# A change to a kernel

A Trainium2 kernel in Tile for eight cores. Each change is traced through the code before it is run; then its result is given, and at the end why.

## The inputs

From the reference program:

~~~python
D_MODEL = 1024
BATCH = 1
SEQ = 1024
DEPTH = 2
GRID_W = 64
CTX_LEN = 256
N_FOURIER_GROUPS = 4
FOURIER_GROUP_DIM = D_MODEL // 8
FOURIER_WIDTH = N_FOURIER_GROUPS * FOURIER_GROUP_DIM
N_SGU_HEADS = 4
SGU_HEAD_DIM = D_MODEL // 8
SGU_WIDTH = N_SGU_HEADS * SGU_HEAD_DIM
CHUNK = 128
EVEN_IN_WIDTH = FOURIER_WIDTH + 2 * SGU_WIDTH
EVEN_OUT_WIDTH = FOURIER_WIDTH + SGU_WIDTH
NA_HEADS = 16
NA_HEAD_DIM = D_MODEL // NA_HEADS
WIN_H = 8
WIN_W = 16
D_FF = 2816
CONV_W = 3
N_MOD = 6
EPS = 1e-6
NEG_INF = -1e30
N_EVEN = (DEPTH + 1) // 2
N_ODD = DEPTH // 2
kernel_name = "hybrid_fourier_sgu_natten_dit"
_drawn_inputs = setup_float32
def setup_float32(seed: int = 0) -> dict:
    key = jax.random.key(0)
    ks = jax.random.split(key, 24)
    nrm = jax.random.normal
    D = D_MODEL
    return {
        "x": nrm(ks[0], (BATCH, SEQ, D), jnp.float32),
        "c": nrm(ks[1], (BATCH, D), jnp.float32),
        "ctx": nrm(ks[2], (BATCH, CTX_LEN, D), jnp.float32),
        "c_ctx": nrm(ks[3], (D,), jnp.float32),
        "norm1_g": 1.0 + 0.1 * nrm(ks[4], (DEPTH, D), jnp.float32),
        "norm2_g": 1.0 + 0.1 * nrm(ks[5], (DEPTH, D), jnp.float32),
        "ada_w": 0.5 * D ** -0.5 * nrm(ks[6], (DEPTH, D, N_MOD * D), jnp.float32),
        "ada_b": 0.02 * nrm(ks[7], (DEPTH, N_MOD * D), jnp.float32),
        "even_w_in": D ** -0.5 * nrm(ks[8], (N_EVEN, D, EVEN_IN_WIDTH), jnp.float32),
        "even_w_s": CHUNK ** -0.5 * nrm(ks[9], (N_EVEN, N_SGU_HEADS, CHUNK, CHUNK), jnp.float32),
        "even_b_s": 1.0 + 0.1 * nrm(ks[10], (N_EVEN, N_SGU_HEADS, CHUNK), jnp.float32),
        "even_w_out": EVEN_OUT_WIDTH ** -0.5 * nrm(ks[11], (N_EVEN, EVEN_OUT_WIDTH, D), jnp.float32),
        "odd_w_qkv": D ** -0.5 * nrm(ks[12], (N_ODD, D, 3 * D), jnp.float32),
        "odd_q_g": 1.0 + 0.1 * nrm(ks[13], (N_ODD, NA_HEAD_DIM), jnp.float32),
        "odd_k_g": 1.0 + 0.1 * nrm(ks[14], (N_ODD, NA_HEAD_DIM), jnp.float32),
        "odd_rpb": 0.1 * nrm(ks[15], (N_ODD, NA_HEADS, 2 * WIN_H - 1, 2 * WIN_W - 1), jnp.float32),
        "odd_w_o": D ** -0.5 * nrm(ks[16], (N_ODD, D, D), jnp.float32),
        "ffn_w_up": D ** -0.5 * nrm(ks[17], (DEPTH, D, 2 * D_FF), jnp.float32),
        "ffn_conv_w": CONV_W ** -0.5 * nrm(ks[18], (DEPTH, CONV_W, D_FF), jnp.float32),
        "ffn_conv_b": 0.02 * nrm(ks[19], (DEPTH, D_FF), jnp.float32),
        "ffn_w_down": D_FF ** -0.5 * nrm(ks[20], (DEPTH, D_FF, D), jnp.float32),
    }
def setup_float32(seed=0):
    import zlib
    import numpy as np
    out = dict(_drawn_inputs(seed))
    spreads = {}
    factors = {'ctx': 2.769,
     'even_b_s': 3.456,
     'odd_q_g': 8.0,
     'odd_k_g': 8.0,
     'odd_rpb': 29.066,
     'ffn_conv_b': 8.0}
    for name, (base, spread) in spreads.items():
        noise = np.random.default_rng([zlib.crc32(name.encode()), seed]).standard_normal(out[name].shape)
        drawn = base * np.exp(spread * noise) if base else spread * noise
        out[name] = __import__('jax').numpy.asarray(drawn.astype(out[name].dtype))
    for name, factor in factors.items():
        out[name] = (out[name] * factor).astype(out[name].dtype)
    return out
def setup_inputs():
    return {k: jnp.asarray(v).astype(jnp.bfloat16) for k, v in setup_float32(0).items()}
~~~

## The kernel

This version passes the check below. Parts that the changes do not touch are left out, as marked.

~~~python
import math
from contextlib import ExitStack
import ml_dtypes
import numpy as np
import concourse.bass as bass
from concourse import mybir
from concourse.kernels.custom_comms.operand import DstId, remote_transfer
from concourse.libnrt import (
    PhysicalAddress,
    get_dma_mask_from_physical,
    logical_to_physical_core_id,
)
BF = mybir.dt.bfloat16
# ... lines 14 to 31 left out
OFFB = [0, 8, 24, 32]
ROW0 = [0, 4]
def host_tables():
    bf = ml_dtypes.bfloat16
    t = {}
    t["ident"] = np.eye(128, dtype=np.float32).astype(bf)
    a = np.arange(128)
    ang = 2 * np.pi * np.outer(a, a) / 128
    t["cs128"] = (np.concatenate([np.cos(ang), np.sin(ang)], 1) / math.sqrt(128)).astype(bf)
# ... lines 41 to 43 left out
    t["dftl"] = full.transpose(0, 2, 1, 3, 4).reshape(2, 128, 4 * 2 * 512).astype(bf).copy()
# ... lines 45 to 47 left out
    t["dftc"] = np.stack([np.cos(ang) / 16.0, -np.sin(ang) / 16.0], 1).reshape(2, 128, 512).astype(bf).copy()
# ... lines 49 to 83 left out
    t["nmask"] = nm.reshape(8, 128, 384).transpose(1, 0, 2).astype(bf).copy()
# ... lines 85 to 87 left out
def kernel(tc, ins, outs):
    nc = tc.nc
    T = {k: nc.inline_tensor(v, name="tbl_" + k) for k, v in host_tables().items()}
    with (
# ... lines 92 to 94 left out
        tc.tile_pool(name="dr", bufs=1, space=bass.MemoryType.DRAM) as dr,
    ):
        with tc.manual_schedule(engines={mybir.EngineType.Activation}):
            body(tc, nc, ins, outs, T, sb, wk, pp, dr)
def body(tc, nc, ins, outs, T, sb, wk, pp, dr):
    def big(name):
        return pp.tile([128, 1024], F32, name=name, tag="big", bufs=3)
    def sm(name, dt=F32):
        return pp.tile([128, 512 if dt == F32 else 1024], dt, name=name, tag="sm", bufs=2)
    cur = [None]
    def tl(shape, dt, name, **kw):
        return cur[0].tile(shape, dt, name=name, **kw)
    def tp(shape, dt, name, **kw):
        return sb.tile(shape, dt, name=name, **kw)
    def after(inst, gate, sync=True):
        if gate is not None:
            c = mybir.DependencyClass.Sync if sync else mybir.DependencyClass.NoSync
            tc.add_manual_dep(inst.ins, gate.ins.name, mybir.DependencyInfo(c, mybir.DependencyReason.DATA), reason="order of loads")
        return inst
    spm = ExitStack()
    spm.enter_context(tc.manual_schedule(engines={mybir.EngineType.SP}))
    mm = nc.tensor.matmul
    pid = nc.sync.partition_id()
    par = pid % 2
    pr = pid // 2
    vpar = nc.vector.partition_id() % 2
    hown0 = tp([128, 8, 166], BF, "hown0", tag="hown")
    hpar0 = tp([128, 8, 166], BF, "hpar0", tag="hpar0")
    rv0 = tp([128, 2, 164], F32, "rv0")
    rs0 = tp([128, 8, 162], BF, "rs0")
    xT = tp([128, 8, 164], F32, "xT", tag="xT")
# ... lines 126 to 138 stand in the diff
    v2 = tl([66, 128], BF, "v2")
    vb = tl([97, 128], BF, "vb")
    ident = tp([128, 128], BF, "ident")
    nc.scalar.dma_start(out=vC[0:8, :], in_=ins["c"][0].rearrange("(k p) -> k p", p=128))
    nc.scalar.dma_start(out=vC[8:16, :], in_=ins["c_ctx"][:].rearrange("(k p) -> k p", p=128))
    nc.scalar.dma_start(out=ident[:], in_=T["ident"][:, :])
    def load_ada(i, gate=None):
        src = ins["ada_w"][i].rearrange("(k p) n -> p k n", p=128)
        ts = tp([128, 8, 256], BF, f"adas{i}", tag="adas")
        tr = tp([128, 8, 512], BF, f"adar{i}", tag="adar")
        def do_s(gate=None):
            after(nc.sync.dma_start(out=ts[:], in_=src[:, :, bass.ds(pid * 256, 256)]), gate)
        def do_r(gate=None):
            for h in range(2):
                after(nc.sync.dma_start(out=tr[:, 4 * h:4 * h + 4, :], in_=src[:, 4 * h:4 * h + 4, bass.ds(pid * 512 + 2048, 512)]), gate)
        return (ts, tr), do_s, do_r
    adaw = [None, None]
    adaw[0], do_s, do_r = load_ada(0)
    do_s()
    xhf = tl([128, 5, 1024], BF, "xhf", tag="xhf")
    for i in range(4):
        nc.sync.dma_start(out=xhf[:, i, :], in_=ins["x"][0][bass.ds(par * 512 + i * 128, 128), :])
# ... lines 161 to 164 left out
    def load_sq(name, src, ks, t=None, gate=None):
# ... lines 166 to 168 left out
        for k in ks:
            after(nc.sync.dma_start(out=t[:, k:k + 2, :], in_=s[:, k:k + 2, :]), gate)
        return t
    def wup_tile(i, j0):
        pool, tag, bufs = (sb, "wupa", 2) if j0 < 4 else (wupb[0], "wupb", 4)
        return pool.tile([128, 8, 2, 256], BF, name=f"wup{i}_{j0}", tag=tag, bufs=bufs)
    def load_up(i, j0, gate=None):
# ... lines 176 to 178 left out
        for gv in range(2):
            after(nc.sync.dma_start(out=t[:, :, gv, 0:n], in_=s[:, :, bass.ds(par * 1408 + gv * 2816 + j0 * 128, n)]), gate)
# ... lines 181 to 189 left out
    mhalf = tp([128, 5], F32, "mhalf")
    nc.gpsimd.memset(mhalf[:], -0.5)
    epst = tp([128, 1], F32, "epst")
    nc.gpsimd.memset(epst[:], EPS)
    front = ExitStack()
    front.enter_context(tc.manual_schedule(engines={mybir.EngineType.PE, mybir.EngineType.DVE}))
# ... lines 196 to 198 left out
    pC = sm("pC", BF)
    nc.scalar.preload_act_table_set("silu_and_others")
    nc.tensor.transpose(pC[:, 0:16], vC[:], ident[0:16, 0:16])
# ... lines 202 to 204 left out
    cctx = ExitStack()
    cc = cctx.enter_context(tc.collective(replica_groups=G8, shared_outs=[b[:] for b in shared], sems=9))
    sems = list(cc.sems)
    def pair_send(sem, dst, src):
        for arm in tc.SwitchCoreId([mybir.EngineType.Pool], n=128):
# ... lines 210 to 219 left out
    def exch(dst, src):
        sem = sems.pop()
        pair_send(sem, dst, src)
        cc.wait_inc(sem, 16, acquire=[dst])
    def bcast(dst, src):
        sem = sems.pop()
        inc = cc.remote_dma_broadcast_einops(dst, src, remote_sem=sem, repeat="R p f -> S p R f")
        return cc.wait_inc(sem, inc, acquire=[dst])
    def a2a(dst, src):
        sem = sems.pop()
        inc = cc.remote_dma_broadcast_einops(dst, src, remote_sem=sem, rearrange="R p S f -> S p R f")
        return cc.wait_inc(sem, inc, acquire=[dst])
    mods = [tp([128, 2, 48], F32, f"mod{i}") for i in range(2)]
    As = [[tp([128, 2, 8], F32, f"A{i}_{n}") for n in range(2)] for i in range(2)]
    def warm(p, t, n):
        for _ in range(n):
            mm(p[:, 0:512], lhsT=ones[:], rhs=t[:, 0, 0:512] if t.shape[2] >= 512 else t[:, 0:2, :].rearrange("p a b -> p (a b)"), start=True, stop=True)
    def ada_mm(i, part, mloc, o):
        nm, base = (2, 0) if part == 0 else (4, 2)
        p = sm(f"pada{i}{part}")
        for m in range(nm):
            for k in range(8):
                mm(p[:, 2 * m:2 * m + 2], lhsT=adaw[i][part][:, k, m * 128:(m + 1) * 128], rhs=svec[:, k, :], start=(k == 0), stop=(k == 7))
        return nc.scalar.copy(mloc[:, o:o + nm, :], p[:, 0:2 * nm].rearrange("p (m v) -> p m v", v=2))
    def ada_put(i, part, e):
        nm, base = (2, 0) if part == 0 else (4, 16)
        b = vec0[:, 32 + 48 * i + base:32 + 48 * i + base + 8 * nm].rearrange("p (r m) -> p r m", r=8)
        for v in range(2):
            o = mods[i][:, v, base:base + 8 * nm].rearrange("p (r m) -> p r m", r=8)
            nc.vector.tensor_tensor(o, e.rearrange("p r (m v) -> p r m v", v=2)[:, :, :, v], b, op=ALU.add)
    def ada_A(i, n):
        a = As[i][n]
        sc = mods[i][:, :, 8 + 24 * n:16 + 24 * n]
        g = vec0[:, 16 * n + 8 * i:8 + 16 * n + 8 * i]
        nc.vector.tensor_scalar(a[:], sc, 1.0, None, op0=ALU.add)
        return nc.vector.tensor_tensor(a[:], a[:], g.unsqueeze(1).to_broadcast([128, 2, 8]), op=ALU.mult)
# ... lines 256 to 260 left out
    mls_done = ada_mm(0, 0, mls, 0)
    bcast(e0s[:], mls[:].rearrange("p m v -> p (m v)"))
    after(nc.sync.dma_start(out=xhf[:, 4, :], in_=ins["ctx"][0][bass.ds(par * 128, 128), :]), mls_done)
    win = tl([128, 8, 3, 128], BF, "win")
    wsrc = ins["even_w_in"][0].rearrange("(k p) n -> p k n", p=128)
    for i in (2, 0, 1):
        nc.sync.dma_start(out=win[:, :, i, :], in_=wsrc[:, :, bass.ds(pr * 128 + i * 512, 128)])
    cs128 = tl([128, 256], BF, "cs128")
    nc.sync.dma_start(out=cs128[:], in_=T["cs128"][:, :])
# ... lines 270 to 272 left out
    for i in range(2):
        nc.sync.dma_start(out=dftl[:, 2 * i:2 * i + 2], in_=T["dftl"][bass.ds(par, 1), :, i * 2048:(i + 1) * 2048].rearrange("a p (c b n) -> (a p) c b n", b=2, c=2))
    dftc = tl([128, 2, 256], BF, "dftc")
    nc.sync.dma_start(out=dftc[:], in_=T["dftc"][bass.ds(par, 1), :, :].rearrange("a p (b n) -> (a p) b n", b=2))
    ws = tl([128, 128], BF, "ws")
    nc.sync.dma_start(out=ws[:], in_=ins["even_w_s"][0][0])
    masks = tp([128, 24], F32, "masks")
    nc.sync.dma_start(out=masks[:], in_=T["masks"][bass.ds(pid, 1), :, :].rearrange("a p n -> (a p) n"))
# ... lines 281 to 286 left out
    wout = load_sq("wout", ins["even_w_out"][0], (4, 6))
    xo = tl([128, 1024], BF, "xo")
    nc.sync.dma_start(out=xo[:], in_=ins["x"][0][bass.ds(pid * 128, 128), :])
    xc = tl([36, 1024], BF, "xc")
    for r0, src in ((0, ins["ctx"][0][bass.ds((pid * 32 + 255) % 256, 1), :]), (1, ins["ctx"][0][bass.ds(pid * 32, 32), :]), (33, ins["ctx"][0][bass.ds((pid * 32 + 32) % 256, 1), :]),
                    (34, ins["x"][0][bass.ds((pid * 128 + 1023) % 1024, 1), :]), (35, ins["x"][0][bass.ds((pid * 128 + 128) % 1024, 1), :])):
# ... lines 293 to 295 left out
    junk = [wk.tile([128, 1024], BF, name="junk", tag="qrr") for _ in range(2)]
    def rows_pow(a, b):
        nc.gpsimd.tensor_scalar(rst[:, a:b], ss[:, a:b], EPS, None, op0=ALU.add)
        nc.gpsimd.tensor_tensor(rst[:, a:b], rst[:, a:b], mhalf[:, a:b], op=ALU.pow)
    def row_sq(i):
        nc.scalar.activation(junk[i % 2][:], xhf[:, i, :], AF.Square, scale=1.0 / 32, accum_out=ss[:, i:i + 1])
    hT = tl([128, 8, 640], BF, "hT")
    A0 = As[0]
    ptx = {}
    def x_trans(i):
        p = ptx[i] = sm("ptx", BF)
        for k in range(8):
            nc.tensor.transpose(p[:, k * 128:(k + 1) * 128], xhf[:, i, k * 128:(k + 1) * 128], ident[:])
    def x_evac(i):
        p3 = ptx[i][:].rearrange("p (k n) -> p k n", n=128)
        o = hT[:, :, i * 128:(i + 1) * 128]
        if i < 4:
# ... lines 313 to 319 stand in the diff
    for i in range(3):
        x_trans(i)
        x_evac(i)
    pv0 = sm("pv0", BF)
    nc.tensor.transpose(pv0[:, 0:32], v0[:], ident[0:32, 0:32])
    nc.tensor.transpose(pv0[:, 32:129], vb[:], ident[0:97, 0:97])
    nc.vector.tensor_copy(vec0[:], pv0[:, 0:129])
    bscol = vec0[:, 128:129]
    ada_put(0, 0, e0s[:])
    ada_A(0, 0)
    x_trans(3)
    x_evac(3)
    x_trans(4)
    warm(pu, adaw[0][0], 4)
    shc = tl([128, 8, 2], BF, "shc")
    for v in range(2):
        nc.vector.tensor_copy(shc[:, :, v], sh(0, 0, v))
    wsc = tl([128, 8, 3, 128], BF, "wsc")
    def w_scale(i, eng):
        eng.tensor_tensor(wsc[:, :, i, :], win[:, :, i, :], A0[0][:, 0, :].unsqueeze(2).to_broadcast([128, 8, 128]), op=ALU.mult)
    w_scale(2, nc.vector)
    x_evac(4)
    w_scale(1, nc.vector)
    def in_rows(p, i_):
        for i0, i1, w in ((0, 4, wsc), (4, 5, win)):
            for k in range(8):
                for i in range(i0, i1):
                    mm(p[:, i * 128:(i + 1) * 128], lhsT=hT[:, k, i * 128:(i + 1) * 128], rhs=w[:, k, i_, :], start=(k == 0 and i == i0), stop=(k == 7), skip_group_check=True)
    bcol = tl([128, 3, 2], F32, "bcol")
    bfc = tl([128, 2], BF, "bfc")
    dgb = tl([128, 4, 128], BF, "dgb")
    brow = tl([128, 4, 128], F32, "brow")
    def shift_col(i):
        p = sm("pbc")
        for k in range(8):
            mm(p[:, 0:2], lhsT=win[:, k, i, :], rhs=shc[:, k, :], start=(k == 0), stop=(k == 7))
        if i == 0:
            nc.scalar.copy(bfc[:], p[:, 0:2])
        else:
            nc.scalar.copy(bcol[:, i, :], p[:, 0:2])
    def shift_dg(i):
        for v in range(2):
            nc.gpsimd.tensor_scalar(dgb[:, 2 * i - 2 + v, :], ident[:], bcol[:, i, v:v + 1], 1.0, op0=ALU.mult, op1=ALU.mult)
    def shift_row(i):
        p = sm("pbr")
# ... lines 365 to 383 stand in the diff
        for i in range(5):
            nc.vector.scalar_tensor_tensor(ra[:, i, :], p[:, i * 128:(i + 1) * 128], rst[:, i:i + 1], brow[:, 2 * i_ - 2 + (i == 4), :], op0=ALU.mult, op1=ALU.add)
        nc.scalar.activation(o, fs[:, 0:640], AF.Gelu_apprx_tanh)
# ... lines 387 to 414 stand in the diff
        for i in range(i0, i0 + n):
            if i0 == 2:
# ... lines 417 to 455 stand in the diff
    for q in range(2):
# ... lines 457 to 483 stand in the diff
    nc.scalar.copy(xT[:, :, 1:129], p[:].rearrange("p (k n) -> p k n", n=128))
    p = sm("pxc", BF)
    for k in range(8):
        nc.tensor.transpose(p[:, k * 36:(k + 1) * 36], xc[:, k * 128:(k + 1) * 128], ident[0:36, 0:36])
    pk_ = p[:, 0:288].rearrange("p (k n) -> p k n", n=36)
    nc.scalar.copy(xT[:, :, 130:164], pk_[:, :, 0:34])
    nc.scalar.copy(xT[:, :, 0:1], pk_[:, :, 34:35])
    nc.scalar.copy(xT[:, :, 129:130], pk_[:, :, 35:36])
    p = sm("pv1", BF)
    nc.tensor.transpose(p[:, 0:24], v1[:, :], ident[0:24, 0:24])
    nc.tensor.transpose(p[:, 32:98], v2[:, :], ident[0:66, 0:66])
    nc.scalar.copy(vec1[:], p[:, 0:24])
# ... lines 496 to 507 stand in the diff
        p = sm("pst" + nm)
        for k in range(8):
            mm(p[:, 0:W], lhsT=ones[:], rhs=sq[:, k, :], start=(k == 0), stop=(k == 7))
        if col:
            for k in range(8):
                mm(p[:, W:W + 1], lhsT=sq[:, k, 0:128], rhs=ones[:, 0:1], start=(k == 0), stop=(k == 7))
            W += 1
        lv = wk.tile([128, 164], F32, name="lv", tag="lv", bufs=1)
        nc.scalar.activation(lv[:, 0:W], p[:, 0:W], AF.Ln, bias=epst[:], scale=1.0 / 1024)
        for dst, a, b in outs_:
            done = nc.scalar.activation(dst, lv[:, a:b], AF.Exp, scale=-0.5)
        return done
    def halo_fix(dst, nsh, k0, k1, cols):
        for c, mc, v in cols:
            nc.vector.scalar_tensor_tensor(dst[:, k0:k1, c], dst[:, k0:k1, c], masks[:, mc:mc + 1], nsh[:, v, mc - 2, k0:k1], op0=ALU.mult, op1=ALU.add)
    def make_nsh(i, nm):
        nsh = tp([128, 2, 2, 8], F32, nm)
        for v in range(2):
            for e in range(2):
                nc.gpsimd.tensor_scalar(nsh[:, v, e, :], sh(i, 1, v), masks[:, 20 + e:21 + e], -1.0, op0=ALU.mult, op1=ALU.mult)
        return nsh
    def proj_res(i, w, a, W, segs, x, h, hp, rv, nsh, cols, nm, nwarm, ks=((0, 1, 2, 3), (4, 5, 6, 7)), between=None):
        nv = len(segs)
        sq = tl([128, 8, W], BF, "sq" + nm, tag="sq")
        for v in range(nv):
            nc.gpsimd.tensor_copy(h[:, :, W + v], sh(i, 1, v))
        P = [sm("py" + nm), sm("py" + nm), big("py" + nm), big("py" + nm)]
        def half(m0, kk):
            p = P[m0 // 2]
            for m in (m0, m0 + 1):
                c = (m - m0) * W
                for k in kk:
                    mm(p[:, c:c + W], lhsT=w[:, k, m * 128:(m + 1) * 128], rhs=a[:, k, :], start=(k == ks[0][0] and m == m0), stop=(k == ks[1][-1]), skip_group_check=True)
        if nwarm:
            warm(big("warm" + nm), w, nwarm)
        for m0 in range(0, 8, 2):
            half(m0, ks[0])
        if between:
# ... lines 546 to 563 stand in the diff
        exch(rv[:, 1, :], rv[:, 0, :])
    seg0 = [(0, 130, 0, 0), (130, 164, 1, 130)]
    x1 = xT
    wup0 = [load_up(0, j0, aT_done) for j0 in (0, 2)]
    adaw[1], ada1_s, ada1_r = load_ada(1)
    zp = tl([30, 128], BF, "zp")
    nc.gpsimd.memset(zp[:], 0.0)
    nc.sync.dma_start(out=zp[:, 48:79], in_=ins["odd_rpb"][0].rearrange("h d c -> (h d) c"))
    z2 = tl([128, 736], BF, "z2")
    nc.gpsimd.memset(z2[:], 0.0)
    scr1 = dr.tile([30, 128], BF, name="scr1")
    nc.sync.dma_start(out=scr1[:], in_=zp[:])
    scr2 = dr.tile([128, 736], BF, name="scr2")
    nc.sync.dma_start(out=scr2[:], in_=z2[:])
    s2 = scr2[:]
    s1_ = scr1[:]
    for h in range(2):
        for B in range(4):
            base = s1_.offset + h * 15 * 128 + 48 + OFFB[B] - 16 * B + 15
# ... lines 583 to 589 stand in the diff
    cctx.close()
    s1a.close()
    wupb = [None]
    s1b = ExitStack()
    wb = ExitStack()
    wupb[0] = wb.enter_context(tc.sbuf_pool(name="wupb", bufs=1, reuse_waits="tile"))
    s2a = wb.enter_context(tc.sbuf_pool(name="s2a", bufs=1, reuse_waits="tile"))
    hall = [s2a.tile([128, 8, 2, 160], BF, name=f"hall{i}", tag=f"hall{i}") for i in range(4)]
    rvall = s2a.tile([128, 8, 161], F32, name="rvall")
    xbr = s2a.tile([128, 8, 16], F32, name="xbr")
    rO = s2a.tile([128, 8, 130], BF, name="rO")
    hpar1 = s2a.tile([128, 8, 131], BF, name="hpar1")
    rv1 = s2a.tile([128, 2, 130], F32, name="rv1")
    rs1 = s2a.tile([128, 1024], BF, name="rs1")
    shared = [e0[1], rs0] + hall + [rvall, xbr, rO, hpar1, rv1]
    cur[0] = s1b.enter_context(tc.sbuf_pool(name="s1b", bufs=1, reuse_waits="tile"))
    def ffn_up(i, W, segs, hown, hpar, rv, wup, act, hook, hook_own=None):
        nv = len(segs)
# ... lines 608 to 610 left out
        nc.vector.tensor_tensor(w3[:], vec2[:, 33 * i:33 * i + 11], vec2[:, 33 * i + 11:33 * i + 22], op=ALU.add)
        nc.vector.tensor_tensor(w3[:], w3[:], vec2[:, 33 * i + 22:33 * i + 33], op=ALU.add)
        def part(j, b):
            h = (hown, hpar)[b]
            p = P[j]
            for gv in range(2):
                o = gv * 512 + b * WW
                for k in range(8):
                    last = mm(p[:, o:o + WW], lhsT=wup[j // 2][:, k, gv, (j % 2) * 128:(j % 2) * 128 + 128], rhs=h[:, k, :], start=(k == 0), stop=(k == 7))
            return last
        pend = []
        def evac(j):
# ... lines 623 to 628 left out
            nc.vector.tensor_scalar(bb[:, 0:nv], p[:, W:WW], w3[:, j:j + 1], cb, op0=ALU.mult, op1=ALU.add)
            nc.vector.tensor_copy(bb[:, 2:2 + nv], p[:, 512 + W:512 + WW])
            T_ = wk.tile([128, 2, W], F32, name="Tt", tag="wA", bufs=3)
            nc.vector.tensor_tensor(T_[:], gp[:, :, 0:W], rv[:], op=ALU.mult)
            t = wk.tile([128, 2, W - 2], F32, name="ct", tag="qrr")
            nc.scalar.mul(t[:], T_[:, :, 0:W - 2], w_[0])
            U = wk.tile([128, 2, W - 2], BF, name="Ut", tag="wC")
            nc.vector.tensor_tensor(U[:], vp[:, :, 1:W - 1], rv[:, :, 1:W - 1], op=ALU.mult)
            nc.vector.scalar_tensor_tensor(t[:], T_[:, :, 1:W - 1], w_[1], t[:], op0=ALU.mult, op1=ALU.add)
            nc.vector.scalar_tensor_tensor(t[:], T_[:, :, 2:W], w_[2], t[:], op0=ALU.mult, op1=ALU.add)
# ... lines 639 to 641 left out
        def fin(j, t, U, bb):
            s = wk.tile([128, 2, W - 2], BF, name="st", tag="wD")
            for a, b, v in segs:
                nc.scalar.activation(s[:, :, a:b], t[:, :, a:b], AF.Silu, bias=bb[:, v:v + 1])
                if j == 10:
                    nc.vector.scalar_tensor_tensor(act[:, j, :, a:b], U[:, :, a:b], bb[:, 2 + v:3 + v], s[:, :, a:b], op0=ALU.add, op1=ALU.mult)
                else:
                    nc.scalar.activation(U[:, :, a:b], U[:, :, a:b], AF.Identity, bias=bb[:, 2 + v:3 + v])
            if j < 10:
                nc.gpsimd.tensor_tensor(act[:, j], U[:], s[:], op=ALU.mult)
# ... lines 652 to 655 left out
        for j in range(11):
            P[j] = big(f"pup{i}")
# ... lines 658 to 668 left out
    bias = tp([128, 2, 8, 384], BF, "bias")
# ... lines 670 to 672 left out
    def build_bias(gate_):
        for h in range(2):
            for R in range(2):
                for B in range(4):
                    base = s2.offset + (h * 4 + B) * 16 * 736 + (11 - 4 * R) * 32
                    src = bass.AP(s2.tensor, base, [[736, 16], [-32, 8], [1, 384]])
                    after(nc.sync.dma_start(out=bias[:, h, R * 4 + B, :], in_=src), gate_)
    def load_masks(gate_):
        after(nc.sync.dma_start(out=sel, in_=T["sel"][:, :].rearrange("p (b e n) -> p b e n", b=4, e=2)), gate_)
        after(nc.sync.dma_start(out=nmask, in_=T["nmask"][:, :, :]), gate_)
    wqkv = tp([128, 8, 3, 128], BF, "wqkv")
    blk = tp([128, 128], BF, "blk")
    def hook_own(j, last):
        if j == 1:
# ... lines 687 to 692 left out
            for i in range(3):
                after(nc.sync.dma_start(out=wqkv[:, :, i, :], in_=s[:, :, bass.ds(pid * 128 + i * 1024, 128)]), last)
# ... lines 695 to 697 left out
    def hook0(j, last):
        if j == 8:
            ada_mm(1, 0, ml1, 0)
            ada_mm(1, 1, ml1, 2)
            bcast(e0[1][:], ml1[:].rearrange("p m v -> p (m v)"))
# ... lines 703 to 708 left out
    cc = cctx.enter_context(tc.collective(replica_groups=G8, shared_outs=[b[:] for b in shared], sems=22))
    sems[:] = list(cc.sems)
    ffn_up(0, 164, [(0, 130, 0), (130, 162, 1)], hown0, hpar0, rv0, wup0, act0, hook0, hook_own)
# ... lines 712 to 718 left out
    nc.gpsimd.tensor_tensor(shd[:], sh(1, 0, 1), sh(1, 0, 0), op=ALU.subtract)
    nc.gpsimd.tensor_copy(shb[:], shd[:].unsqueeze(2).to_broadcast([128, 8, 128]))
# ... lines 721 to 723 left out
    hqt = tp([128, 8, 160], BF, "hq", tag="hpar0")
    hq = [hqt[:, 2 * i:2 * i + 2, :] for i in range(4)]
    sq = tl([128, 8, 162], BF, "sqb", tag="sq")
    A1 = As[1]
    def dn_send(m0):
        f = lambda t: t[:, m0:m0 + 2, :].rearrange("p a b -> p (a b)")
        exch(f(rs0), f(ps0))
    def dn_recv(m0):
        for m in (m0, m0 + 1):
            for s0, s1, v, _ in seg1:
                nc.vector.scalar_tensor_tensor(x2[:, m, s0:s1], rs0[:, m, s0:s1], gate(0, 1, v)[:, m:m + 1], x1[:, m, s0 + 1:s1 + 1], op0=ALU.mult, op1=ALU.add)
            for a, b, v, oa in ((0, 128, 0, 0), (130, 162, 1, 128)):
                nc.scalar.activation(hq[m // 2][:, m % 2, oa:oa + b - a], x2[:, m, a:b], AF.Identity, scale=A1[0][:, v, m:m + 1])
            nc.gpsimd.tensor_tensor(sq[:, m, :], x2[:, m, :], x2[:, m, :], op=ALU.mult)
        i = m0 // 2
        bcast(hall[i][:].rearrange("p r a b -> p r (a b)"), hq[i].rearrange("p a b -> p (a b)"))
    D = {}
    def dn_mm(m0, b, js):
        if (m0, b) not in D:
            D[m0, b] = big("pdn0p") if b else sm("pdn0o")
        p = D[m0, b]
        for m in (m0, m0 + 1):
            c = (m - m0) * 162
            for j in js:
                mm(p[:, c:c + 162], lhsT=wdn0[:, j, m * 128:(m + 1) * 128], rhs=act0[:, j, b, :], start=(j == 0 and m == m0), stop=(j == 10), skip_group_check=True)
        if js[-1] == 10 and b:
            nc.scalar.copy(ps0[:, m0:m0 + 2, :], p[:, 0:324].rearrange("p (m w) -> p m w", m=2))
        elif js[-1] == 10:
            for m in (m0, m0 + 1):
                c = (m - m0) * 162
                for s0, s1, v, _ in seg1:
                    nc.vector.scalar_tensor_tensor(x1[:, m, s0 + 1:s1 + 1], p[:, c + s0:c + s1], gate(0, 1, v)[:, m:m + 1], x1[:, m, s0 + 1:s1 + 1], op0=ALU.mult, op1=ALU.add)
    with tc.manual_schedule(engines={mybir.EngineType.PE}):
        for js in (range(8), range(8, 9)):
            for m0, b in ((0, 1), (0, 0), (2, 1)):
                dn_mm(m0, b, js)
        for m0 in range(0, 8, 2):
            for b in (1, 0):
                dn_mm(m0, b, range(9, 11) if m0 + 1 - b < 2 else range(11))
            dn_send(m0)
            if m0:
                dn_recv(m0 - 2)
    dn_recv(6)
    pb = sm("pb")
    for i in range(2):
        for k in range(8):
            mm(pb[:, 2 * i:2 * i + 2], lhsT=wqkv[:, k, i, :], rhs=sh1[:, k, :], start=(k == 0), stop=(k == 7))
    for k in range(8):
        mm(pb[:, 4:6], lhsT=wqkv[:, k, 2, :], rhs=sh1[:, k, :], start=(k == 0), stop=(k == 7))
    for k in range(8):
        mm(pb[:, 128:256], lhsT=shb[:, k, :], rhs=wqkv[:, k, 2, :], start=(k == 0), stop=(k == 7))
# ... lines 775 to 779 left out
    ordered = ExitStack()
    ordered.enter_context(tc.manual_schedule(engines={mybir.EngineType.PE, mybir.EngineType.DVE}))
    pk, pkc, pq = big("pk"), sm("pkc"), big("pq")
    def qk_mm(k):
        hh = hall[k // 2][:, :, k % 2, :]
        st, sp = (k == 0), (k == 7)
        for a in range(2):
            mm(pk[:, a * 512:(a + 1) * 512], lhsT=wqkv[:, k, 1, :], rhs=hh[:, 4 * a:4 * a + 4, 0:128], start=st, stop=sp)
        mm(pkc[:, 0:256], lhsT=wqkv[:, k, 1, :], rhs=hh[:, :, 128:160], start=st, stop=sp)
        for a in range(2):
            mm(pq[:, a * 512:(a + 1) * 512], lhsT=wqkv[:, k, 0, :], rhs=hh[:, 4 * a:4 * a + 4, 0:128], start=st, stop=sp)
    for k in range(4):
        qk_mm(k)
    st_done = fm_stats(sq, 162, "b", [(rvq[:, 0:128], 0, 128), (rvq[:, 128:161], 130, 163)], col=True)
    rv_sent = bcast(rvall[:], rvq[:])
# ... lines 795 to 797 left out
    bcast(xbr[:], xb[:].rearrange("p k e -> p (k e)"))
    for k in range(4, 8):
        qk_mm(k)
    s1b.close()
    s2_ = ExitStack()
    cur[0] = s2_.enter_context(tc.sbuf_pool(name="s2", bufs=1, reuse_waits="tile"))
# ... lines 804 to 810 left out
    pvv = big("pvv")
    def v_mm(*Rs):
        for R in Rs:
            for k in range(8):
                mm(pvv[:, R * 128:(R + 1) * 128], lhsT=hall[k // 2][:, R, k % 2, 0:128], rhs=wqkv[:, k, 2, :], start=(k == 0), stop=(k == 7))
    Vw = [None] * 4
    def v_win(B):
        Vw[B] = tl([128, 4, 128], BF, f"Vw{B}", tag=f"Vw{B}")
        p = sm("pvw")
        for e in range(2):
            mm(p[:, 0:512], lhsT=sel[:, B, e, :], rhs=vsb[:].rearrange("p (i e) d -> p e i d", e=2)[:, e], start=(e == 0), stop=(e == 1))
        nc.scalar.copy(Vw[B][:].rearrange("p i d -> p (i d)"), p[:, 0:512])
    gq, gk = vec1[:, 22:23], vec1[:, 23:24]
    gqk = tl([128, 1], F32, "gqk")
    nc.vector.scalar_tensor_tensor(gqk[:], gq, 0.125, gk, op0=ALU.mult, op1=ALU.mult)
    def add_mask(h, R):
        nc.vector.tensor_tensor(bias[:, h, 4 * R:4 * R + 4, :], bias[:, h, 4 * R:4 * R + 4, :], nmask[:, 4 * R:4 * R + 4, :], op=ALU.add)
# ... lines 828 to 830 left out
    rl = lambda a: rvall[:, 4 * a:4 * a + 4, 0:128]
    segs = [(pkc, 0, 256, bqk[:, 3:4], 1024, rvall[:, :, 128:160]), (pk, 0, 512, bqk[:, 2:3], 0, rl(0)), (pk, 512, 512, bqk[:, 2:3], 512, rl(1)),
            (pq, 0, 512, bqk[:, 0:1], None, rl(0)), (pq, 512, 512, bqk[:, 0:1], None, rl(1))]
    Q = {}
    def sA(i):
        ps, a, n, b_, o, rvv = segs[i]
        kr = wk.tile([128, 512], F32, name="kr", tag="wA", bufs=3)
        r_ = rvv.shape[1]
        Q["inst"] = nc.vector.tensor_tensor(kr[:, 0:n].rearrange("p (r c) -> p r c", r=r_), ps[:, a:a + n].rearrange("p (r c) -> p r c", r=r_), rvv, op=ALU.mult)
        sq_ = wk.tile([128, 512], BF, name="qsq", tag="wC")
        Q[i] = [kr, sq_, None]
    def sQ(i):
        kr, sq_, _ = Q[i]
        n, b_ = segs[i][2], segs[i][3]
        nc.scalar.activation(sq_[:, 0:n], kr[:, 0:n], AF.Square, bias=b_)
    def sG(i):
        kr = Q[i][0]
        nc.gpsimd.tensor_scalar(kr[:], kr[:], segs[i][3], gqk[:], op0=ALU.add, op1=ALU.mult)
    def sB(i):
        n = segs[i][2]
        p = sm("pqs")
        mm(p[:, 0:n], lhsT=blk[:], rhs=Q[i][1][:, 0:n], start=True, stop=True)
        rr = wk.tile([128, 512], F32, name="qrr")
        nc.scalar.activation(rr[:, 0:n], p[:, 0:n], AF.Ln, bias=epst[:], scale=1.0 / 64)
        nc.scalar.activation(rr[:, 0:n], rr[:, 0:n], AF.Exp, scale=-0.5)
        Q[i][2] = rr
    def sC(i):
        ps, a, n, b_, o, _ = segs[i]
        kr, _, rr = Q[i]
        if o is not None:
            nc.vector.scalar_tensor_tensor(kh[:, o:o + n], kr[:, 0:n], b_, rr[:, 0:n], op0=ALU.add, op1=ALU.mult)
        else:
            R = a // 512
            eng = nc.gpsimd if R else nc.vector
            v4 = lambda x: x.rearrange("p (r b c) -> p r b c", b=4, c=16)
            for B in range(4):
                eng.tensor_tensor(qh[:, R, B].rearrange("p c r -> p r c"), v4(kr[:])[:, :, B, :], v4(rr[:])[:, :, B, :], op=ALU.mult)
# ... lines 868 to 872 left out
    pool_order = ExitStack()
    pool_order.enter_context(tc.manual_schedule(engines={mybir.EngineType.Pool}))
    vsb = tl([128, 8, 128], BF, "vsb", tag="oT")
    def v_row(R0, R1):
        nc.vector.tensor_tensor(vsb[:, R0:R1, :], pvv[:, R0 * 128:R1 * 128].rearrange("p (r d) -> p r d", d=128), rvall[:, R0:R1, 160:161].to_broadcast([128, R1 - R0, 128]), op=ALU.mult)
# ... lines 878 to 893 left out
    prc = sm("prc")
    for a in range(2):
        mm(prc[:, a:1 + a], lhsT=rvc[0:1, a * 128:(a + 1) * 128], rhs=onef[:], start=True, stop=True)
# ... lines 897 to 962 left out
    def a_pv(j):
        R, B, _ = units[2 * j]
# ... lines 965 to 977 left out
    def a_oT(j, po):
        R, B, _ = units[2 * j]
# ... lines 980 to 999 left out
        for e, col, m0 in ((1, 0, 4), (0, 129, 12)):
# ... lines 1001 to 1058 left out
    def hook1(j, last):
        nonlocal cc
        if j == 5:
            tail["g"] = [tp([128, 8, 512], BF, f"gat{i}", tag="wupa", bufs=2) for i in range(2)]
            cctx.close()
            cc = cctx.enter_context(tc.collective(replica_groups=G8, shared_outs=[rs1[:]] + [g[:] for g in tail["g"]], sems=6))
# ... lines 1065 to 1098 left out
    with tc.manual_schedule(engines={mybir.EngineType.PE, mybir.EngineType.DVE}):
# ... lines 1100 to 1123 left out
~~~

## The check

Each version is built for the chip and then run in the instruction-level simulator with its race detector on. The run must end, and the outputs must be finite and agree with the reference within bounds. A version can fail by a data race, a semaphore race, a deadlock, NaN or inf, wrong values, a read of memory that it has not written, or a refusal by the build. The simulator fills memory that was never written with NaN and refuses most reads of bytes that still belong to an earlier tile. Tile gives a tile its slot at its first write; tiles of one tag take their slots in the order in which the code first writes them, while other ready work may be reordered; a deadlock over slots is found when the kernel is built.

## Change 1, to the kernel above

~~~diff
--- before.py
+++ after.py
@@ -126,13 +126,11 @@
     e0 = [None, tp([128, 8, 12], F32, "e0_1")]
     s1a = ExitStack()
     cur[0] = s1a.enter_context(tc.sbuf_pool(name="s1a", bufs=1))
-    rFl = tl([128, 8, 130], BF, "rFl")
-    rFc = tl([128, 8, 34], BF, "rFc")
-    rGl = tl([128, 8, 130], BF, "rGl")
-    rGc = tl([128, 8, 34], BF, "rGc")
+    rF = tl([128, 8, 164], BF, "rF")
+    rG = tl([128, 8, 164], BF, "rG")
     e0s = tl([128, 8, 4], F32, "e0s")
     e0r = tl([128, 8, 8], F32, "e0r")
-    shared = [e0s, e0r, rFl, rFc, rGl, rGc, hpar0, rv0]
+    shared = [e0s, e0r, rF, rG, hpar0, rv0]
     vC = tl([16, 128], BF, "vC")
     v0 = tl([32, 128], BF, "v0")
     v1 = tl([24, 128], BF, "v1")
@@ -313,7 +311,7 @@
             nc.vector.tensor_copy(o, p3)
         else:
             nc.vector.tensor_tensor(o, p3, A0[0][:, 1, :].unsqueeze(2).to_broadcast([128, 8, 128]), op=ALU.mult)
-    pf, pv, pu = big("pf"), big("pv"), big("pu")
+    pv, pu, pf = big("pv"), big("pu"), big("pf")
     for i in range(5):
         row_sq(i)
     warm(pu, adaw[0][0], 2)
@@ -365,19 +363,22 @@
         o = slice(2 * i - 2, 2 * i)
         mm(p[:, 0:256], lhsT=ones[:], rhs=dgb[:, o, :].rearrange("p a b -> p (a b)"), start=True, stop=True)
         nc.scalar.copy(brow[:, o, :].rearrange("p a b -> p (a b)"), p[:, 0:256])
-    with tc.manual_schedule(engines={mybir.EngineType.Pool}):
-        rows_pow(0, 2)
-        rows_pow(2, 4)
-        rows_pow(4, 5)
-        shift_col(2)
-        shift_dg(2)
-        w_scale(0, nc.gpsimd)
-        shift_col(1)
-        shift_dg(1)
+    fpool = ExitStack()
+    fpool.enter_context(tc.manual_schedule(engines={mybir.EngineType.Pool}))
+    Fx = tl([128, 8, 164], BF, "Fx")
+    Gx = tl([128, 10, 164], BF, "Gx")
+    for t in (Fx, Gx):
+        nc.gpsimd.memset(t[:], 0.0)
+    rows_pow(0, 2)
+    rows_pow(2, 4)
+    rows_pow(4, 5)
+    shift_col(2)
+    shift_dg(2)
+    w_scale(0, nc.gpsimd)
+    shift_col(1)
+    shift_dg(1)
     in_rows(pv, 2)
     shift_row(2)
-    in_rows(pu, 1)
-    shift_row(1)
     fs = tl([128, 2560], F32, "fs", tag="xhf")
     ra = fs[:, 0:640].rearrange("p (a b) -> p a b", b=128)
     def row_act(p, i_, o):
@@ -387,28 +388,41 @@
     vg = fs[:, 640:1280].rearrange("p (a b) -> p a b", b=128)
     row_act(pv, 2, fs[:, 640:1280])
     vsq = tl([128, 128], F32, "vsq")
+    vsd = tl([128, 128], F32, "vsd")
     vss = tl([128, 5], F32, "vss")
     vr = tl([128, 5], F32, "vr")
+    in_rows(pu, 1)
+    shift_row(1)
+    shift_col(0)
+    wsT = tl([128, 128], BF, "wsT")
+    p = sm("pws", BF)
+    nc.tensor.transpose(p[:, 0:128], ws[:], ident[:])
     for i in range(5):
-        nc.scalar.activation(vsq[:], vg[:, i, :], AF.Square, accum_out=vss[:, i:i + 1])
+        if i % 2:
+            nc.vector.scalar_tensor_tensor(vsd[:], vg[:, i, :], 1.0, vg[:, i, :], op0=ALU.mult, op1=ALU.mult, accum_out=vss[:, i:i + 1])
+        else:
+            nc.scalar.activation(vsq[:], vg[:, i, :], AF.Square, accum_out=vss[:, i:i + 1])
+    nc.scalar.copy(wsT[:], p[:, 0:128])
     uR = fs[:, 1280:1920]
     row_act(pu, 1, uR)
     nc.vector.tensor_scalar(vss[:], vss[:], 1.0 / 128, EPS, op0=ALU.mult, op1=ALU.add)
     nc.gpsimd.tensor_tensor(vr[:], vss[:], mhalf[:], op=ALU.pow)
     vc = tl([128, 640], BF, "vc")
     nc.vector.tensor_tensor(vc[:].rearrange("p (a b) -> p a b", b=128), vg[:], vr[:].unsqueeze(2).to_broadcast([128, 5, 128]), op=ALU.mult)
-    wsT = tl([128, 128], BF, "wsT")
-    p = sm("pws", BF)
-    nc.tensor.transpose(p[:, 0:128], ws[:], ident[:])
-    nc.scalar.copy(wsT[:], p[:, 0:128])
     for a, b, w in ((0, 512, wsc), (512, 640, win)):
         for k in range(8):
             mm(pf[:, a:b], lhsT=w[:, k, 0, :], rhs=hT[:, k, a:b], start=(k == 0), stop=(k == 7))
     fT = tl([128, 640], BF, "fT", tag="fT")
     nc.scalar.copy(fT[:], pf[:, 0:640])
+    pS = big("pS")
+    warm(pS, adaw[0][0], 4)
+    p = sm("pcF")
+    mm(p[:, 0:2], lhsT=cs128[:, 0:128], rhs=bfc[:], start=True, stop=True)
+    cF = tl([128, 2], F32, "cF")
+    nc.scalar.mul(cF[:], p[:, 0:2], 8.0)
     fcs = tl([128, 5, 256], BF, "fcs")
-    def ch_dft(i0):
-        p = sm("pdc")
+    pF = big("pF")
+    def ch_dft(i0, p):
         n = min(2, 5 - i0)
         for i in range(i0, i0 + n):
             mm(p[:, (i - i0) * 256:(i - i0 + 1) * 256], lhsT=fT[:, i * 128:(i + 1) * 128], rhs=cs128[:], start=True, stop=True)
@@ -417,39 +431,32 @@
                 nc.vector.tensor_scalar(fcs[:, i, :], p[:, (i - i0) * 256:(i - i0 + 1) * 256], rst[:, i:i + 1], None, op0=ALU.mult)
             else:
                 nc.scalar.mul(fcs[:, i, :], p[:, (i - i0) * 256:(i - i0 + 1) * 256], rst[:, i:i + 1])
-    ch_dft(0)
-    ch_dft(2)
-    ch_dft(4)
-    shift_col(0)
-    pS = big("pS")
+    ch_dft(0, sm("pdc"))
+    ch_dft(2, sm("pdc"))
+    ch_dft(4, pF[:, 512:1024])
     for a, b in ((0, 512), (512, 640)):
         mm(pS[:, a:b], lhsT=wsT[:], rhs=vc[:, a:b], start=True, stop=True)
+    mlr = tl([128, 4, 2], F32, "mlr")
+    ada_mm(0, 1, mlr, 0)
     gR = tl([128, 640], BF, "gR")
     nc.vector.scalar_tensor_tensor(gR[:], pS[:, 0:640], bscol, uR, op0=ALU.add, op1=ALU.mult)
     pFs = sm("pFs")
     for i in range(4):
         mm(pFs[:, 0:512], lhsT=fcs[:, i, 128:256], rhs=dftl[:, i, 1, :], start=(i == 0), stop=(i == 3))
+    bcast(e0r[:], mlr[:].rearrange("p m v -> p (m v)"))
     S_ = fs[:, 1920:2432]
     nc.scalar.copy(S_, pFs[:, 0:512])
-    Fl = tl([128, 8, 130], BF, "Fl")
-    Fc = tl([128, 8, 34], BF, "Fc")
-    Gl = tl([128, 10, 130], BF, "Gl")
-    Gc = tl([128, 10, 34], BF, "Gc")
-    for t in (Fl, Fc, Gl, Gc):
-        nc.gpsimd.memset(t[:], 0.0)
+    nc.vector.scalar_tensor_tensor(S_[:, 0:1], cF[:, 0:1], 2.0, S_[:, 0:1], op0=ALU.mult, op1=ALU.add)
+    parts = ((0, 128, 0), (130, 32, 512))
     pG = sm("pG", BF)
     for i in range(5):
         nc.tensor.transpose(pG[:, i * 128:(i + 1) * 128], gR[:, i * 128:(i + 1) * 128], ident[:])
-    for t, w, base in ((Gl, 128, 0), (Gc, 32, 512)):
-        n = 4 * w
-        s4 = lambda x: x.rearrange("p (s w) -> p s w", w=w)
+    for o, w, base in parts:
         own = bass.ds(vpar * 4 + 1, 4)
-        nc.vector.tensor_copy(t[:, own, 1:w + 1], s4(pG[:, base:base + n]))
-        nc.vector.tensor_copy(t[:, bass.ds(vpar * 4 + 2, 4), 0:1], t[:, own, w:w + 1])
-        gG = nc.vector.tensor_copy(t[:, bass.ds(vpar * 4, 4), w + 1:w + 2], t[:, own, 1:2])
-    a2a(rGl[:], Gl[:, 1:9, :])
-    a2a(rGc[:], Gc[:, 1:9, :])
-    pF = big("pF")
+        nc.vector.tensor_copy(Gx[:, own, o + 1:o + w + 1], pG[:, base:base + 4 * w].rearrange("p (s w) -> p s w", w=w))
+        nc.vector.tensor_copy(Gx[:, bass.ds(vpar * 4 + 2, 4), o:o + 1], Gx[:, own, o + w:o + w + 1])
+        nc.vector.tensor_copy(Gx[:, bass.ds(vpar * 4, 4), o + w + 1:o + w + 2], Gx[:, own, o + 1:o + 2])
+    a2a(rG[:], Gx[:, 1:9, :])
     for i in range(4):
         mm(pF[:, 0:512], lhsT=fcs[:, i, 0:128], rhs=dftl[:, i, 0, :], start=(i == 0), stop=(i == 3))
     pFc = sm("pFc")
@@ -457,27 +464,20 @@
         mm(pFc[:, 0:256], lhsT=fcs[:, 4, q * 128:(q + 1) * 128], rhs=dftc[:, q, :], start=(q == 0), stop=(q == 1))
     for i in range(4):
         mm(pFc[:, 256:257], lhsT=fcs[:, i, 0:128], rhs=alt[:], start=(i == 0), stop=(i == 3))
-    mm(pFc[:, 258:260], lhsT=cs128[:, 0:128], rhs=bfc[:], start=True, stop=True)
-    cF = tl([128, 2], F32, "cF")
-    nc.scalar.mul(cF[:], pFc[:, 258:260], 8.0)
-    nc.vector.scalar_tensor_tensor(S_[:, 0:1], cF[:, 0:1], 2.0, S_[:, 0:1], op0=ALU.mult, op1=ALU.add)
-    nc.vector.tensor_tensor(Fl[:, 0:4, 1:129], pF[:, 0:512].rearrange("p (s w) -> p s w", w=128), S_[:].rearrange("p (s w) -> p s w", w=128), op=ALU.add)
+    nc.vector.tensor_tensor(Fx[:, 0:4, 1:129], pF[:, 0:512].rearrange("p (s w) -> p s w", w=128), S_.rearrange("p (s w) -> p s w", w=128), op=ALU.add)
     def rev(a, start, dims):
         return bass.AP(a.tensor, a.offset + start, [list(a.ap[0])] + dims)
-    nc.vector.tensor_tensor(Fl[:, 4, 2:129], rev(pF[:, 0:512], 511, [[-1, 127]]), rev(S_, 511, [[-1, 127]]), op=ALU.subtract)
-    nc.vector.tensor_tensor(Fl[:, 5:8, 1:129], rev(pF[:, 0:512], 384, [[-128, 3], [-1, 128]]), rev(S_, 384, [[-128, 3], [-1, 128]]), op=ALU.subtract)
-    nc.scalar.copy(Fl[:, 4, 1:2], pFc[:, 256:257])
-    nc.scalar.copy(Fc[:, :, 1:33], pFc[:, 0:256].rearrange("p (s w) -> p s w", w=32))
-    nc.scalar.activation(Fc[:, 0, 1:2], pFc[:, 0:1], AF.Identity, bias=cF[:, 1:2])
-    for t, w in ((Fl, 128), (Fc, 32)):
-        nc.gpsimd.tensor_copy(t[:, 1:8, 0:1], t[:, 0:7, w:w + 1])
-        gF = nc.gpsimd.tensor_copy(t[:, 0:7, w + 1:w + 2], t[:, 1:8, 1:2])
-    a2a(rFl[:], Fl[:])
-    a2a(rFc[:], Fc[:])
+    nc.vector.tensor_tensor(Fx[:, 4, 2:129], rev(pF[:, 0:512], 511, [[-1, 127]]), rev(S_, 511, [[-1, 127]]), op=ALU.subtract)
+    nc.vector.tensor_tensor(Fx[:, 5:8, 1:129], rev(pF[:, 0:512], 384, [[-128, 3], [-1, 128]]), rev(S_, 384, [[-128, 3], [-1, 128]]), op=ALU.subtract)
+    nc.scalar.copy(Fx[:, 4, 1:2], pFc[:, 256:257])
+    nc.scalar.copy(Fx[:, :, 131:163], pFc[:, 0:256].rearrange("p (s w) -> p s w", w=32))
+    nc.scalar.activation(Fx[:, 0, 131:132], pFc[:, 0:1], AF.Identity, bias=cF[:, 1:2])
+    for o, w, _ in reversed(parts):
+        nc.gpsimd.tensor_copy(Fx[:, 1:8, o:o + 1], Fx[:, 0:7, o + w:o + w + 1])
+        gF = nc.gpsimd.tensor_copy(Fx[:, 0:7, o + w + 1:o + w + 2], Fx[:, 1:8, o + 1:o + 2])
+    a2a(rF[:], Fx[:])
+    fpool.close()
     load_sq("wout", ins["even_w_out"][0], (0, 2), t=wout, gate=gF)
-    mlr = tl([128, 4, 2], F32, "mlr")
-    ada_mm(0, 1, mlr, 0)
-    bcast(e0r[:], mlr[:].rearrange("p m v -> p (m v)"))
     p = sm("pxo", BF)
     for k in range(8):
         nc.tensor.transpose(p[:, k * 128:(k + 1) * 128], xo[:, k * 128:(k + 1) * 128], ident[:])
@@ -496,12 +496,10 @@
     nc.scalar.copy(vec2[:], p[:, 32:98])
     nc.scalar.preload_act_table_set("natural_log_exp_and_others")
     aT = tl([128, 8, 164], BF, "aT")
-    def fold(o, rl, rc):
-        vl = rl[:].rearrange("p (g e) f -> p g e f", e=2)
-        vcx = rc[:].rearrange("p (g e) f -> p g e f", e=2)
-        nc.vector.tensor_tensor(aT[:, o:o + 4, 0:130], vl[:, :, 0, :], vl[:, :, 1, :], op=ALU.add)
-        return nc.vector.tensor_tensor(aT[:, o:o + 4, 130:164], vcx[:, :, 0, :], vcx[:, :, 1, :], op=ALU.add)
-    aT_done = fold(4, rGl, rGc)
+    def fold(o, r):
+        v = r[:].rearrange("p (g e) f -> p g e f", e=2)
+        return nc.vector.tensor_tensor(aT[:, o:o + 4, :], v[:, :, 0, :], v[:, :, 1, :], op=ALU.add)
+    aT_done = fold(4, rG)
     ada_put(0, 1, e0r[:])
     ada_A(0, 1)
     def fm_stats(sq, W, nm, outs_, col=False):
@@ -546,18 +544,26 @@
             between()
         for m0 in range(0, 8, 2):
             half(m0, ks[1])
+        f = lambda t, m0: t[:, m0:m0 + 4, :].rearrange("p a b -> p (a b)")
         for m0 in range(0, 8, 2):
             p = P[m0 // 2]
             for m in (m0, m0 + 1):
                 c = (m - m0) * W
                 for s0, s1, v, _ in segs:
                     nc.vector.scalar_tensor_tensor(x[:, m, s0:s1], p[:, c + s0:c + s1], gate(i, 0, v)[:, m:m + 1], x[:, m, s0:s1], op0=ALU.mult, op1=ALU.add)
-                    nc.scalar.activation(h[:, m, s0:s1], x[:, m, s0:s1], AF.Identity, scale=As[i][1][:, v, m:m + 1])
-                nc.gpsimd.tensor_tensor(sq[:, m, :], x[:, m, :], x[:, m, :], op=ALU.mult)
+                nc.scalar.activation(h[:, m, segs[0][0]:segs[0][1]], x[:, m, segs[0][0]:segs[0][1]], AF.Identity, scale=As[i][1][:, 0, m:m + 1])
+                if m % 4 == 3:
+                    nc.scalar.activation(sq[:, m, :], x[:, m, :], AF.Square)
+                else:
+                    nc.gpsimd.tensor_tensor(sq[:, m, :], x[:, m, :], x[:, m, :], op=ALU.mult)
             if m0 in (2, 6):
-                halo_fix(h, nsh, m0 - 2, m0 + 2, cols)
-                f = lambda t: t[:, m0 - 2:m0 + 2, :].rearrange("p a b -> p (a b)")
-                exch(f(hp), f(h))
+                q0 = m0 - 2
+                for s0, s1, v, _ in segs[1:]:
+                    nc.vector.tensor_tensor(h[:, q0:q0 + 4, s0:s1], x[:, q0:q0 + 4, s0:s1], As[i][1][:, v, q0:q0 + 4].unsqueeze(2).to_broadcast([128, 4, s1 - s0]), op=ALU.mult)
+            if m0 in (4, 6):
+                q0 = 0 if m0 == 4 else 4
+                halo_fix(h, nsh, q0, q0 + 4, cols)
+                exch(f(hp, q0), f(h, q0))
         fm_stats(sq, W, nm, [(rv[:, 0, :], 0, W)])
         for c, mc, v in cols:
             nc.vector.tensor_scalar(rv[:, 0, c:c + 1], rv[:, 0, c:c + 1], masks[:, mc:mc + 1], masks[:, mc + 18:mc + 19], op0=ALU.mult, op1=ALU.add)
@@ -583,7 +589,7 @@
             src = bass.AP(s1_.tensor, base, [[128, 15], [-1, 16], [1, 32]])
             dst = bass.AP(s2.tensor, s2.offset + (h * 4 + B) * 16 * 736 + 4 * 32, [[32, 15], [736, 16], [1, 32]])
             nc.sync.dma_start(out=dst, in_=src)
-    proj_res(0, wout, aT, 164, seg0, x1, hown0, hpar0, rv0, make_nsh(0, "nsh0"), [(0, 2, 0), (129, 3, 0), (130, 2, 1), (163, 3, 1)], "a", 4, ks=((4, 5, 6, 7), (0, 1, 2, 3)), between=lambda: fold(0, rFl, rFc))
+    proj_res(0, wout, aT, 164, seg0, x1, hown0, hpar0, rv0, make_nsh(0, "nsh0"), [(0, 2, 0), (129, 3, 0), (130, 2, 1), (163, 3, 1)], "a", 4, ks=((4, 5, 6, 7), (0, 1, 2, 3)), between=lambda: fold(0, rF))
     front.close()
     spm.close()
     nc.scalar.preload_act_table_set("silu_and_others")
~~~

### Trace

1. Hunks in order.
 - Receive tiles: `rFl/rFc/rGl/rGc` become `rF`, `rG` `[128,8,164]`, and `shared` follows.
 - `pv, pu, pf` are called in another order (tag "big", 3 slots of two banks).
 - `fpool` holds Pool in code order from the `Fx`/`Gx` memsets to `a2a(rF...)`.
 - `in_rows(pu,1)`, `shift_row(1)`, `shift_col(0)` and the `ws` transpose move. Two of the five squares go to DVE through `vsd`.
 - `pS` gets four warm matmuls, `pcF`/`cF` come early, and `ch_dft(4)` writes `pF[:,512:1024]`.
 - `ada_mm(0,1)` and `bcast(e0r)` move forward; four a2a calls become two.
 - `fold` takes one tile.
 - `proj_res` splits the h writes, puts some squares on ACT, and issues its first `exch` two trips later.

2. Receive layout. Do `rG` and `Gx[:, 1:9, :]` agree? `Gx` is `[128,10,164]`, so the slice is 8 by 164 and matches `rG[:]`. `Fx[:]` is 8 by 164, like `rF`. Bytes: 8·130·2 + 8·34·2 = 2624 = 8·164·2; `Gx` is 3280 B against 2600+680. The only real growth is `vsd`, 512 B per partition; a full total cannot be formed from the printed lines.

3. Columns of `Gx`, by hand for `parts = ((0,128,0),(130,32,512))`. For o=0, own columns are 1..128, left halo 0, right halo 129. For o=130, own columns are 131..162, left halo 130, right halo 163. The sources are `o+w` (128, 162) and `o+1` (1, 131), which are the old `w` and `1` shifted by o. `pG` slices are 0:512 and 512:640, with 640 columns transposed. With vpar=1, own is slots 5..8, left-halo destinations 6..9, right-halo destinations 4..7; all lie below 10. Unwritten slots hold zero from the memset at the head of `fpool`. `fold` views 164 columns, pairs e=0 and e=1, and fills the whole of `aT[:, o:o+4, :]`. Matches the old result.

4. Columns of `Fx`. Latent 1:129 is filled by the DVE sums and by `Fx[:,4,1:2]`; context by `Fx[:,:,131:163]`, with 131 of slot 0 rewritten later on the same ACT order. The halo copies run for (130,32) then (0,128): 130 from 162, 163 from 131, 0 from 128, 129 from 1. All those sources are written before, and Tile tracks the ACT and DVE writers. `gF` is still bound for `load_sq(... gate=gF)`.

5. Semaphores. `sems=9`; pops are now e0s, e0r, rG, rF, two h exchanges and one rv exchange, that is 7. Each pop is a distinct semaphore, so no wait can be met by a different transfer. Two stay unused, and no printed line requires that all be used.

6. "big" slots. First writes: `warm(pu)` takes one, `in_rows(pv)` a second, the `pf` matmuls the third; so the reordered `big()` calls change nothing. `warm(pS)` needs a release. `pv` is last read by the DVE rows of `row_act(pv)`, which need only `in_rows(pv)` and `shift_row(2)`, both earlier on PE. `pF` is first written by `ch_dft(4)` and can take `pu`'s slot, released by `row_act(pu)`, whose PE inputs `in_rows(pu)` and `shift_row(1)` are also earlier. No cycle.

7. "sm" slots, two of them, in write order: pbr(1), pbc(0), pws, pcF, pdc, pdc, pada, pFs, pG, pFc.
 - pws waits for the `brow` copy; pcF waits for `bfc`.
 - The first pdc waits for the `wsT` copy. On ACT that sits behind Square 0, 2, 4, which need only Gelu(pv).
 - The second pdc waits for `cF`, placed on ACT before the `ch_dft(0)` multiplies. pada needs the first pdc, evacuated by ACT.
 - pFs needs the second, evacuated on DVE behind `vc`. `vc` needs Pool's `vr`, behind `shift_dg(1)`.
 - pG needs pada's copy; pFc needs the `S_` copy.
 Each wait points to earlier code on every held engine.

8. Could holding Pool in order deadlock? Its sequence is memsets, `rows_pow`, `shift_dg(2)`, `w_scale(0)`, `shift_dg(1)`, `vr`, e0r send, rG send, Fx copies, rF send. If a receive wait sat on Pool, every core would still send e0r before awaiting rG, and rG before rF. The inputs, `mlr` (ACT) and `gR`/`Gx` (DVE), need no later Pool work. `shift_dg(2)` needs `bcol` from an earlier PE/ACT pair. Closed by identical order on all cores.

9. Does `ada_mm(0,1)` read `adaw[0][1]` before its load? The `do_r` call is in a left-out line. The region from the old place of `ada_mm` back to its new place is wholly printed and holds no `do_r`, so the load is still traced earlier, and not behind the `gF`-gated SP loads in that region.

10. Bank use in `pF`. `ch_dft(4)` writes 512:768, the second bank, in one start/stop group; ACT reads it. The later accumulation is 0:512, the first bank. The Trainium skill's PSUM page states that different banks do not collide and that a zero region is one bank. In `pS` the warm columns 0:512 are overwritten by a start=True matmul before `gR` reads them. `pcF` columns 0:2 are read as such; `cF` corrects `S_[:,0:1]` after the ACT copy and before the sums use it.

11. New DVE square: `scalar_tensor_tensor(vsd[:], vg[:, i, :], 1.0, vg[:, i, :], mult, mult, accum_out=vss[:, i:i+1])`. Operands are SBUF fp32, both inputs starting at partition 0. i=1 and i=3 go to DVE, 0, 2, 4 to ACT; all five columns are written before `vss` is scaled. Is the accumulator a sum? The Trainium skill does not say which operation this form's accumulator applies. A sum over 128 gives the old value; a product would give wrong values. This stays open as risk.

12. `proj_res`, layer 0. m0=0: ACT writes h 0:130 for m=0,1. m0=2: the same for 2,3, then DVE writes 130:164 for 0..3. m0=4: m=4,5, then `halo_fix` on 0..3, columns 0,129,130,163, all written, and the first send. m0=6: DVE writes context for 4..7, fixes, and sends 4..7. Columns 164,165 come from the Pool copies at the start. The broadcast `As[i][1][:, v, q0:q0+4]` to `[128,4,34]` matches h and x. `sq` for m=3 and 7 comes from ACT Square, the rest from Pool; all eight precede `fm_stats`. In layer 1, `hpar1` with 131 columns implies one segment, so `segs[1:]` is empty and v=0 fits.

13. Weighing. Slots, columns, semaphores and orders hold on the printed lines. The riskiest new access is the DVE accumulator into `vss`, whose columns are all filled before `vss` is scaled; the sum meaning remains unproved. Next is the longer Pool hold, closed by step 8. The forecast is a pass.

Verdict before the run: it passes the check (chance of passing: 77 in 100).

### Result

The version passed the check.

## Why change 1 passed

A near version read memory that it had not written, or went out of bounds:

~~~text
concourse.bass_interp.WorkerFailure: Worker process crashed during simulation: 1 (exit code 1), 2 (exit code 1), 3 (exit code 1), 4 (exit code 1), 5 (exit code 1), 6 (exit code 1), 7 (exit code 1), 8 (exit code 1)
Worker 1 raised RuntimeError: Attempt to read data for sbuf tensor vr_405 (id: 64) accessed memory that's uninitialized
(The other workers' errors are in this exception's `raised`, and on stderr.)
~~~

From that version to this one:

~~~diff
--- before.py
+++ after.py
@@ -364,13 +364,18 @@
         mm(p[:, 0:256], lhsT=ones[:], rhs=dgb[:, o, :].rearrange("p a b -> p (a b)"), start=True, stop=True)
         nc.scalar.copy(brow[:, o, :].rearrange("p a b -> p (a b)"), p[:, 0:256])
-    with tc.manual_schedule(engines={mybir.EngineType.Pool}):
-        rows_pow(0, 2)
-        rows_pow(2, 4)
-        rows_pow(4, 5)
-        shift_col(2)
-        shift_dg(2)
-        w_scale(0, nc.gpsimd)
-        shift_col(1)
-        shift_dg(1)
+    fpool = ExitStack()
+    fpool.enter_context(tc.manual_schedule(engines={mybir.EngineType.Pool}))
+    Fx = tl([128, 8, 164], BF, "Fx")
+    Gx = tl([128, 10, 164], BF, "Gx")
+    for t in (Fx, Gx):
+        nc.gpsimd.memset(t[:], 0.0)
+    rows_pow(0, 2)
+    rows_pow(2, 4)
+    rows_pow(4, 5)
+    shift_col(2)
+    shift_dg(2)
+    w_scale(0, nc.gpsimd)
+    shift_col(1)
+    shift_dg(1)
     in_rows(pv, 2)
     shift_row(2)
@@ -402,4 +407,5 @@
     row_act(pu, 1, uR)
     nc.vector.tensor_scalar(vss[:], vss[:], 1.0 / 128, EPS, op0=ALU.mult, op1=ALU.add)
+    nc.gpsimd.tensor_tensor(vr[:], vss[:], mhalf[:], op=ALU.pow)
     vc = tl([128, 640], BF, "vc")
     nc.vector.tensor_tensor(vc[:].rearrange("p (a b) -> p a b", b=128), vg[:], vr[:].unsqueeze(2).to_broadcast([128, 5, 128]), op=ALU.mult)
@@ -438,9 +444,8 @@
     for i in range(4):
         mm(pFs[:, 0:512], lhsT=fcs[:, i, 128:256], rhs=dftl[:, i, 1, :], start=(i == 0), stop=(i == 3))
+    bcast(e0r[:], mlr[:].rearrange("p m v -> p (m v)"))
     S_ = fs[:, 1920:2432]
     nc.scalar.copy(S_, pFs[:, 0:512])
     nc.vector.scalar_tensor_tensor(S_[:, 0:1], cF[:, 0:1], 2.0, S_[:, 0:1], op0=ALU.mult, op1=ALU.add)
-    Fx = tl([128, 8, 164], BF, "Fx")
-    Gx = tl([128, 10, 164], BF, "Gx")
     parts = ((0, 128, 0), (130, 32, 512))
     pG = sm("pG", BF)
@@ -452,4 +457,5 @@
         nc.vector.tensor_copy(Gx[:, bass.ds(vpar * 4 + 2, 4), o:o + 1], Gx[:, own, o + w:o + w + 1])
         nc.vector.tensor_copy(Gx[:, bass.ds(vpar * 4, 4), o + w + 1:o + w + 2], Gx[:, own, o + 1:o + 2])
+    a2a(rG[:], Gx[:, 1:9, :])
     for i in range(4):
         mm(pF[:, 0:512], lhsT=fcs[:, i, 0:128], rhs=dftl[:, i, 0, :], start=(i == 0), stop=(i == 3))
@@ -467,14 +473,9 @@
     nc.scalar.copy(Fx[:, :, 131:163], pFc[:, 0:256].rearrange("p (s w) -> p s w", w=32))
     nc.scalar.activation(Fx[:, 0, 131:132], pFc[:, 0:1], AF.Identity, bias=cF[:, 1:2])
-    with tc.manual_schedule(engines={mybir.EngineType.Pool}):
-        for t in (Fx, Gx):
-            nc.gpsimd.memset(t[:], 0.0)
-        nc.gpsimd.tensor_tensor(vr[:], vss[:], mhalf[:], op=ALU.pow)
-        bcast(e0r[:], mlr[:].rearrange("p m v -> p (m v)"))
-        a2a(rG[:], Gx[:, 1:9, :])
-        for o, w, _ in reversed(parts):
-            nc.gpsimd.tensor_copy(Fx[:, 1:8, o:o + 1], Fx[:, 0:7, o + w:o + w + 1])
-            gF = nc.gpsimd.tensor_copy(Fx[:, 0:7, o + w + 1:o + w + 2], Fx[:, 1:8, o + 1:o + 2])
-        a2a(rF[:], Fx[:])
+    for o, w, _ in reversed(parts):
+        nc.gpsimd.tensor_copy(Fx[:, 1:8, o:o + 1], Fx[:, 0:7, o + w:o + w + 1])
+        gF = nc.gpsimd.tensor_copy(Fx[:, 0:7, o + w + 1:o + w + 2], Fx[:, 1:8, o + 1:o + 2])
+    a2a(rF[:], Fx[:])
+    fpool.close()
     load_sq("wout", ins["even_w_out"][0], (0, 2), t=wout, gate=gF)
     p = sm("pxo", BF)
~~~

The easiest place to break was the order in which `vr` and the two exchange tiles are written and read. Tile takes dependencies from the order in which the code is traced, so a read traced before its write gets no edge to it.

Here `nc.gpsimd.tensor_tensor(vr[:], vss[:], mhalf[:], op=ALU.pow)` stands directly before the DVE multiply into `vc` that reads `vr[:].unsqueeze(2)`. The memsets of `Fx` and `Gx` likewise stand at the head of `fpool`, before the copies that fill them.

The near version kept the early Pool block (`rows_pow` to `shift_dg(1)`) and gathered the later Pool work into a second block near the end, to hold Pool in order there. The `pow` then came after the `vc` multiply, and nothing else printed writes `vr`. All eight workers crashed, and worker 1 reports `vr_405` as "uninitialized", which is that multiply's read.

In the same block the memset of `Gx` followed the copies from `pG`, and that of `Fx` followed its sums. In code order those would have zeroed filled data; that effect was not run, since the crash came first.

This version keeps Pool in order by opening `fpool` early and closing it after `a2a(rF[:], Fx[:])`, so each Pool instruction stays at its place in the code. The rule comes from how Tile tracks accesses; the message confirms the read.

On a chip. No chip run of this version is shown, and a pass in the simulator leaves that open.

The trace in hindsight. Steps 3 and 4 decided it for `Gx` and `Fx`: memset at the head of `fpool`, every source written before. The `vr` order, which the near version broke, appears only in passing: step 7 says "`vc` needs Pool's `vr`" and step 8 lists `vr` after `shift_dg(1)`; no step quotes the write before the read.

Recounted: 2624 bytes, 3280 against 3280, seven semaphores, slots up to 9. Step 1 has a wrong count: the first `exch` of `proj_res` moves from `m0` = 2 to `m0` = 4, which is one trip later, not two; step 12 has it right. Step 6's "need only" is too narrow: the DVE rows of `row_act(pv)` also read `rst`, which Pool's `rows_pow` writes at an earlier place in `fpool`, so its conclusion holds.

Step 11's doubt, whether `accum_out` sums, is settled for the simulator by the pass. Step 9 rested on the left-out `do_r` call, and step 12 inferred layer 1's single segment from a width of 131; the pass shows no failure there.

To carry over. When instructions are gathered into a manual-order block or moved out of one, check for each tile that its write or memset still stands in the code before every read and before the data it would overwrite.
